# A change to a kernel

A Trainium2 kernel in Tile. Each change is traced through the code before it is run; then its result is given, and at the end why.

## The inputs

From the reference program:

~~~python
D_MODEL = 1024
BATCH = 1
SEQ = 512
DEPTH = 1
CHUNK = 64
RMS_EPS = 1e-6
N_BRANCHES = 3
GLA_HEADS = 4
GLA_DK = 128
GLA_DV = 128
GLA_GATE_RANK = 16
GLA_GATE_NORM = 16.0
GLA_KEY_W = GLA_HEADS * GLA_DK
GLA_VAL_W = GLA_HEADS * GLA_DV
ATT_HEADS = 8
ATT_HD = 64
ATT_W = ATT_HEADS * ATT_HD
ATT_LEFT_CHUNKS = 8
REL_MAX = 256
REL_SIZE = REL_MAX + CHUNK
GDN_HEADS = 4
GDN_DK = 128
GDN_DV = 128
GDN_KEY_W = GDN_HEADS * GDN_DK
GDN_VAL_W = GDN_HEADS * GDN_DV
GDN_CONV_CH = 2 * GDN_KEY_W + GDN_VAL_W
CONV_W = 4
FFN_HIDDEN = -(-(8 * D_MODEL) // (3 * 256)) * 256
IN_WIDTHS = (GLA_KEY_W, GLA_KEY_W, GLA_VAL_W, GLA_VAL_W, GLA_GATE_RANK,
             ATT_W, ATT_W, ATT_W,
             GDN_KEY_W, GDN_KEY_W, GDN_VAL_W, GDN_VAL_W, GDN_HEADS, GDN_HEADS,
             N_BRANCHES * D_MODEL)
IN_W = sum(IN_WIDTHS)
kernel_name = 'hybrid_gla_chunkattn_gdn_block'
F32 = jnp.float32
_first_inputs = setup_inputs
_narrow_inputs = setup_inputs
~~~

The reference program's inputs, by name, type and shape:

~~~text
x: float32 [1, 512, 1024]
mix_norm_g: float32 [1, 1024]
w_in: float32 [1, 1024, 8728]
gla_w_gate_up: float32 [1, 16, 512]
gla_b_gate: float32 [1, 512]
gla_norm_g: float32 [1, 128]
att_rel_bias: float32 [1, 8, 320]
gdn_conv_w: float32 [1, 4, 1536]
gdn_a_log: float32 [1, 4]
gdn_dt_bias: float32 [1, 4]
gdn_norm_g: float32 [1, 128]
w_branch_gla: float32 [1, 512, 1024]
w_branch_att: float32 [1, 512, 1024]
w_branch_gdn: float32 [1, 512, 1024]
w_out: float32 [1, 1024, 1024]
ffn_norm_g: float32 [1, 1024]
w_ffn_in: float32 [1, 1024, 5632]
w_ffn_out: float32 [1, 2816, 1024]
final_norm_g: float32 [1024]
~~~

## The kernel

This version passes the check below. Parts that the changes do not touch are left out, as marked.

~~~python
from contextlib import ExitStack
import numpy as np
import concourse.bass as bass
from concourse import mybir
F32 = mybir.dt.float32
F32R = mybir.dt.float32r
U32 = mybir.dt.uint32
AF = mybir.ActivationFunctionType
ALU = mybir.AluOpType
AX = mybir.AxisListType
PSUM = bass.MemoryType.PSUM
DRAM = bass.MemoryType.DRAM
P = 128
S = 512
D = 1024
KT = D // P
NT = S // P
H = 4
AH = 8
FH = 2816
FT = FH // P
EPS = 1e-6
NEG = -1e30
NU, ND, NTMP = 25, 16, 6
HP = 10000
LNEXP = "natural_log_exp_and_others"
C_BG, C_GLAG, C_GDNG, C_CONV, C_SGN, C_DT, C_AL, NPAR = 0, 4, 5, 6, 54, 55, 56, 57
def trunk(ctx, tc, a, out, dbg=None):
    nc = tc.nc
    dbg = dbg or {}
    def tap(name, ap):
        if name in dbg:
            nc.sync.dma_start(dbg[name], ap)
    cp = ctx.enter_context(tc.tile_pool(name="cp", bufs=1))
    wp = ctx.enter_context(tc.tile_pool(name="wp", bufs=3))
    up = ctx.enter_context(tc.tile_pool(name="up", bufs=NU))
    dp = ctx.enter_context(tc.tile_pool(name="dp", bufs=ND))
    tp = ctx.enter_context(tc.tile_pool(name="tp", bufs=NTMP))
    op = ctx.enter_context(tc.tile_pool(name="op", bufs=4))
    xp_ = ctx.enter_context(tc.tile_pool(name="xp", bufs=2))
    hp = ctx.enter_context(tc.tile_pool(name="hp", bufs=4))
    st = ctx.enter_context(tc.tile_pool(name="st", bufs=1))
    pb = ctx.enter_context(tc.tile_pool(name="pb", bufs=3, space=PSUM))
    pq = ctx.enter_context(tc.tile_pool(name="pq", bufs=5, space=PSUM))
    dr = ctx.enter_context(tc.tile_pool(name="dr", bufs=1, space=DRAM))
    cnt = [0]
    def nm(s):
        cnt[0] += 1
        return f"{s}_{cnt[0]}"
    def U(s, dt=F32):
        return up.tile([P, 512], dt, tag="u", name=nm(s))
    def DT(s, dt=F32):
        return dp.tile([P, 512], dt, tag="d", name=nm(s))
    def TT(s, dt=F32):
        return tp.tile([P, 512], dt, tag="t", name=nm(s))
    def XT_(s, tag, dt=F32):
        return xp_.tile([P, 512], dt, tag=tag, name=nm(s))
    def BIG(s):
        return pb.tile([P, 512], F32, tag="pb", name=nm(s))
    def SM(s):
        return pq.tile([P, 512], F32, tag="pq", name=nm(s))
    def h4(t):
        return t.rearrange("p (h n) -> p h n", n=128)
    V, A, G, T = nc.vector, nc.scalar, nc.gpsimd, nc.tensor
    def neg_abs(o, x):
        V.scalar_tensor_tensor(o, x, -1.0, x, op0=ALU.mult, op1=ALU.min)
    cst = cp.tile([P, 8 * P], F32, name="cst")
    nc.sync.dma_start(cst[:, 0:P], a["cst"][:, 0:P])
    ident = cst[:, 0:P]
    par = cp.tile([P, NPAR], F32, name="par")
    eps = cp.tile([P, 1], F32, name="eps")
    G.memset(eps, EPS)
    one = cp.tile([P, 1], F32, name="one")
    G.memset(one, 1.0)
    def bc_row(i):
        t = wp.tile([P, D], F32, tag="w", name=nm("gb"))
        src = a["gn"]
        nc.sync.dma_start(t, bass.AP(tensor=src.tensor, offset=src.offset + i * D, ap=[[0, P], [1, D]]))
        return t
    def load_w(src, n=1024):
        with tc.high_priority(offset=HP):
            raw = wp.tile([P, n], F32, tag="w", name=nm("w"))
            dst = raw if len(src.shape) == 2 else raw.rearrange("p (k c) -> p k c", c=src.shape[2])
            nc.sync.dma_start(dst, src)
            hi = wp.tile([P, n], F32R, tag="wh", name=nm("wh"), bufs=3)
            A.copy(hi, raw)
            lo = wp.tile([P, n], F32R, tag="wl", name=nm("wl"), bufs=3)
            V.tensor_tensor(lo, raw, hi.bitcast(F32), op=ALU.subtract)
        return hi, lo
    def mm3(ps, lh, ll, rh, rl, first, last):
        T.matmul(ps, lh, rh, start=first, stop=False)
        T.matmul(ps, lh, rl, start=False, stop=False)
        T.matmul(ps, ll, rh, start=False, stop=last)
    def preload(after):
        with tc.high_priority():
            p = A.preload_act_table_set(LNEXP)
        if after is not None:
            tc.add_manual_dep(p.ins, after.ins.name,
                              mybir.DependencyInfo(mybir.DependencyClass.NoSync, mybir.DependencyReason.DATA),
                              reason="act tables")
    def rsqrt(y, v):
        n = y.shape[1:]
        t = st.tile([P, 16], F32, tag="nw", name=nm("nw"), bufs=4)
        t = t[:, 0:int(np.prod(n))]
        if len(n) == 2:
            t = t.rearrange("p (a b) -> p a b", b=n[1])
        A.activation(t, v, AF.Ln)
        A.activation(y, t, AF.Exp, scale=-0.5)
        V.tensor_tensor(t, y, y, op=ALU.mult)
        V.tensor_tensor(t, t, v, op=ALU.mult)
        V.tensor_scalar(t, t, -0.5, 1.5, op0=ALU.mult, op1=ALU.add)
        V.tensor_tensor(y, y, t, op=ALU.mult)
    def rms_factor(xs):
        ss = st.tile([P, 2], F32, tag="ss", name=nm("ss"), bufs=4)
        for n in range(2):
            sq = TT("sq")
            A.activation(sq, xs[n], AF.Square, accum_out=ss[:, n:n + 1])
        V.tensor_tensor(ss[:, 0:1], ss[:, 0:1], ss[:, 1:2], op=ALU.add)
        V.tensor_scalar(ss[:, 0:1], ss[:, 0:1], 1.0 / D, EPS, op0=ALU.mult, op1=ALU.add)
        rsqrt(ss[:, 1:2], ss[:, 0:1])
        return ss[:, 1:2]
    def norm_T(xs, t, gb, hhi, hlo):
        rs = rms_factor(xs)
        for n in range(2):
            xn = TT("xn")
            V.scalar_tensor_tensor(xn, xs[n], rs, gb[:, 512 * n:512 * n + 512], op0=ALU.mult, op1=ALU.mult)
            ps = SM("nT")
            for k in range(4):
                T.transpose(ps[:, k * P:(k + 1) * P], xn[:, k * P:(k + 1) * P], ident)
            ph = h4(ps)
            A.copy(hhi[n][:, :, t * P:(t + 1) * P], ph)
            V.tensor_tensor(hlo[n][:, :, t * P:(t + 1) * P], ph,
                            hhi[n][:, :, t * P:(t + 1) * P].bitcast(F32), op=ALU.subtract)
    class HT:
        def __init__(self, s):
            self.h = [hp.tile([P, 4, S], F32R, tag="hT", name=nm(s + "h")) for _ in range(2)]
            self.l = [hp.tile([P, 4, S], F32R, tag="hT", name=nm(s + "l")) for _ in range(2)]
        def hi(self, k, sl=slice(None)):
            return self.h[k // 4][:, k % 4, sl]
        def lo(self, k, sl=slice(None)):
            return self.l[k // 4][:, k % 4, sl]
    preload(None)
    hT = HT("hT")
    xts = []
    for t in range(NT):
        xt = wp.tile([P, D], F32, tag="w", name=nm("x"))
# ... lines 147 to 151 left out
    smask = cp.tile([P, S], F32, name="smask")
    G.memset(smask, 1.0)
    G.memset(smask.rearrange("p (c n) -> p c n", n=P)[:, :, 0:1], 0.0)
    def pcol(i, sl=slice(None)):
        return par[sl, i:i + 1]
    def cs(c):
        return slice(c * P, (c + 1) * P)
    def bcn(t):
        return t.unsqueeze(2).to_broadcast([P, 4, P])
    def proj_T(src):
        wh, wl = load_w(src)
        ps = BIG("pj")
        for k in range(KT):
            mm3(ps, wh[:, cs(k)], wl[:, cs(k)], hT.hi(k), hT.lo(k), k == 0, k == KT - 1)
        return ps
    def proj_nat(i):
        outs = [U("val") for _ in range(NT)]
        for nh in range(2):
            w = [load_w(a["wv"][i, nh, kh]) for kh in range(2)]
            for tt in range(2):
                ps = BIG("pv")
                for t2 in range(2):
                    t = 2 * tt + t2
                    reg = ps[:, 256 * t2:256 * t2 + 256]
                    for k in range(KT):
                        wh, wl = w[k // 4]
                        r = slice((k % 4) * 256, (k % 4) * 256 + 256)
                        mm3(reg, hT.hi(k, cs(t)), hT.lo(k, cs(t)), wh[:, r], wl[:, r], k == 0, k == KT - 1)
                for t2 in range(2):
                    A.copy(outs[2 * tt + t2][:, 256 * nh:256 * nh + 256], ps[:, 256 * t2:256 * t2 + 256])
        return outs
    def gate_proj(base, s):
        r = []
        for i in range(2):
            z = op.tile([P, 2, S], F32, tag="o", name=nm(s))
            for h in range(2):
                ps = proj_T(a["wb"][base + 2 * i + h])
                A.copy(z[:, h, :], ps)
            preload(A.activation(z, z, AF.Silu))
            r += [z[:, 0, :], z[:, 1, :]]
        return r
    GQ, GK, GV, GZ, LR, LK, LQ, AQ, AK, MG = 0, 4, 8, 12, 16, 20, 24, 28, 32, 36
    gq, gk, gv = [], [], []
    for base, dst, cc in ((GK, gk, 4), (GV, gv, 8), (GQ, gq, 0)):
        for h in range(H):
            ps = proj_T(a["wb"][base + h])
# ... lines 198 to 212 left out
    lrs = U("lrs", F32R)[0:112]
# ... lines 214 to 216 left out
    negA = st.tile([8, 1], F32, name="negA")
# ... lines 218 to 222 left out
    V.tensor_scalar(ly, psl[R8], pcol(C_SGN, R8), pcol(C_DT, R8), op0=ALU.mult, op1=ALU.add)
    neg_abs(la, ly)
    A.activation(la, la, AF.Exp)
    A.activation(la, la, AF.Ln, bias=one[R8])
    V.scalar_tensor_tensor(la, ly, 0.0, la, op0=ALU.max, op1=ALU.add)
    V.tensor_scalar(la, la, negA, None, op0=ALU.mult)
    V.tensor_tensor_scan(gc, smask[R8], la, 0.0, op0=ALU.mult, op1=ALU.add)
# ... lines 230 to 241 left out
    def nat(s):
        return st.tile([P, H, NT], F32, name=s)
# ... lines 244 to 248 left out
    k2, q2, rs, bs, bb, nco, qe = nat("k2"), nat("q2"), nat("rs"), nat("bs"), nat("bb"), nat("nco"), nat("qe")
    def sumsq(ps, dst):
        sq = TT("sq")
        A.activation(sq, ps, AF.Square)
        V.tensor_reduce(dst, h4(sq), axis=AX.X, op=ALU.add)
    Ad = dr.tile([H, NT, P, P], F32, name="Ad")
    Td = dr.tile([2, H, NT, P, P], F32, name="Td")
    zero = TT("zero")
    G.memset(zero, 0.0)
    for i in range(2):
        for h in range(H):
            nc.gpsimd.dma_start(Td[i, h].rearrange("c i j -> i c j"), h4(zero))
    Ah, ATh = [], []
    for h in range(H):
        ps = SM("rb")
        T.matmul(ps, sel[:, h, :], gcs, start=True, stop=True)
        E = DT("E")
        V.tensor_tensor(h4(E), h4(ps), bcn(gcn[:, h, :]), op=ALU.subtract)
        V.tensor_copy(gl[:, h, :], h4(ps)[:, :, P - 1])
        eg = TT("eg")
        A.activation(eg, ps, AF.Exp)
        neg_abs(E, E)
        A.activation(E, E, AF.Exp)
        V.tensor_tensor(dj[:, h, :], gl[:, h, :], gcn[:, h, :], op=ALU.subtract)
        A.activation(dj[:, h, :], dj[:, h, :], AF.Exp)
        A.activation(egl[:, h, :], gl[:, h, :], AF.Exp)
        pk = SM("kT")
        for c in range(NT):
            T.transpose(pk[:, cs(c)], gk[h][:, cs(c)], ident)
        sumsq(pk, k2[:, h, :])
        ps = SM("qT")
        for c in range(NT):
            T.transpose(ps[:, cs(c)], gq[h][:, cs(c)], ident)
        sumsq(ps, q2[:, h, :])
        V.tensor_scalar(qe[:, h, :], q2[:, h, :], EPS, 128.0 * EPS, op0=ALU.add, op1=ALU.mult)
        V.tensor_scalar(k2[:, h, :], k2[:, h, :], EPS, None, op0=ALU.add)
        rsqrt(rs[:, h, :], k2[:, h, :])
# ... lines 286 to 288 left out
        Es = TT("Es")
        G.affine_select(h4(Es), h4(E), pattern=[[0, NT], [-1, P]], compare_op=ALU.is_gt, fill=0.0,
                        base=0, channel_multiplier=1)
        G.tensor_tensor(h4(Es), h4(Es), bcn(bb[:, h, :]), op=ALU.mult)
        G.affine_select(h4(E), h4(E), pattern=[[0, NT], [1, P]], compare_op=ALU.is_ge, fill=0.0,
                        base=0, channel_multiplier=-1)
        ps = SM("kk")
        for c in range(NT):
            T.matmul(ps[:, cs(c)], gk[h][:, cs(c)], gk[h][:, cs(c)], start=True, stop=True)
        am = DT("A")
        V.tensor_tensor(am, ps, Es, op=ALU.mult)
        nc.gpsimd.dma_start(Ad[h].rearrange("c i j -> i c j"), h4(am))
        Ah.append(am)
        ps = SM("qk")
        for c in range(NT):
            T.matmul(ps[:, cs(c)], gk[h][:, cs(c)], gq[h][:, cs(c)], start=True, stop=True)
        V.tensor_tensor(E, ps, E, op=ALU.mult)
        ATh.append(E)
        V.tensor_tensor(gq[h], gq[h], eg, op=ALU.mult)
        pv = SM("vT")
        for c in range(NT):
            T.transpose(pv[:, cs(c)], gv[h][:, cs(c)], ident)
        V.tensor_tensor(h4(gv[h]), h4(pv), bcn(bs[:, h, :]), op=ALU.mult)
    BK = wp.tile([P, D], F32, tag="w", name="BK").rearrange("p (i j) -> p i j", j=32)
    X = DT("X").rearrange("p (i j) -> p i j", j=16)
    TMP = TT("TMP")
    def dblk(t, b):
        r = t[:, :, 32 * b:32 * b + 32, 32 * b:32 * b + 32]
        return r.rearrange("h c i j -> (h c) i j")
    for b in range(4):
        for u in range(2):
            nc.gpsimd.dma_start(BK[64 * u + 16 * b:64 * u + 16 * b + 16], dblk(Ad, b))
    G.memset(X, 0.0)
    Xf = X.rearrange("p i j -> p (i j)")
    G.memset(Xf[0:64, 0:512:33], 1.0)
    G.memset(Xf[64:128, 16:512:33], 1.0)
    for j in range(31):
        n, w = 31 - j, j // 2 + 1
        tm = TMP[:, 0:n * w].rearrange("p (i j) -> p i j", j=w)
        V.tensor_tensor(tm, BK[:, j + 1:, j:j + 1].to_broadcast([P, n, w]),
                        X[:, j:j + 1, 0:w].to_broadcast([P, n, w]), op=ALU.mult)
        V.tensor_tensor(X[:, j + 1:, 0:w], X[:, j + 1:, 0:w], tm, op=ALU.subtract)
    XF = BK[0:64]
    V.tensor_copy(XF[:, :, 0:32:2], X[0:64])
    V.tensor_copy(XF[:, :, 1:32:2], X[64:128])
    XT = wp.tile([P, D], F32, tag="w", name="XT")[0:64].rearrange("p (i j) -> p i j", j=32)
    V.tensor_copy(XT.rearrange("p j i -> p i j"), XF)
    for b in range(4):
        nc.gpsimd.dma_start(dblk(Td[0], b), XF[16 * b:16 * b + 16])
        nc.gpsimd.dma_start(dblk(Td[1], b), XT[16 * b:16 * b + 16])
    Uh = []
    for h in range(H):
        Tt, Ut = DT("T"), DT("U")
        nc.gpsimd.dma_start(h4(Tt), Td[0, h].rearrange("c i j -> i c j"))
        nc.gpsimd.dma_start(h4(Ut), Td[1, h].rearrange("c i j -> i c j"))
        a4, t4, u4 = h4(Ah[h]), h4(Tt), h4(Ut)
        w1 = SM("w1")
        w1s = TT("w1s")
        for o in (0, 64):
            lo_, hi_ = slice(o, o + 32), slice(o + 32, o + 64)
            for c in range(NT):
                T.matmul(w1[lo_, 32 * c:32 * c + 32], a4[hi_, c, lo_], u4[hi_, c, hi_], start=True, stop=True,
                         tile_position=(o + 32, o))
            A.copy(w1s[lo_, 0:128], w1[lo_, 0:128])
        y1 = SM("y1")
        for o in (0, 64):
# ... lines 355 to 364 left out
        L, R = slice(0, 64), slice(64, 128)
# ... lines 366 to 369 left out
        w2s = TT("w2s")
        A.copy(w2s[L, 0:256], w2[L, 0:256])
        y2 = SM("y2")
        for c in range(NT):
# ... lines 374 to 376 left out
        Uh.append(Ut)
    zg = gate_proj(GZ, "zg")
    def head_out(ps, epsc, gcol, gate, mk):
        ss = st.tile([P, NT], F32, tag="hss", name=nm("hss"), bufs=4)
        f = st.tile([P, NT], F32, tag="hsf", name=nm("hsf"), bufs=4)
        sumsq(ps, ss)
        if epsc is None:
            V.tensor_scalar(ss, ss, 1.0 / 128, 128.0 * EPS, op0=ALU.mult, op1=ALU.add)
        else:
            V.scalar_tensor_tensor(ss, ss, 1.0 / 128, epsc, op0=ALU.mult, op1=ALU.add)
        rsqrt(f, ss)
        on = TT("on")
        V.tensor_tensor(h4(on), h4(ps), bcn(f), op=ALU.mult)
        pt = SM("oT")
        for c in range(NT):
            T.transpose(pt[:, cs(c)], on[:, cs(c)], ident)
        og = TT("og")
        V.scalar_tensor_tensor(og, pt, pcol(gcol), gate, op0=ALU.mult, op1=ALU.mult)
        oh, ol = mk("oh", F32R), mk("ol", F32R)
        A.copy(oh, og)
        V.tensor_tensor(ol, og, oh.bitcast(F32), op=ALU.subtract)
        return oh, ol
    def S1(s):
        return st.tile([P, P], F32, tag="S1", name=nm(s), bufs=8)
    o_gdn = []
    for h in range(H):
        vb = gv[h]
        pk = SM("kT")
# ... lines 405 to 409 left out
        for c in range(NT):
# ... lines 411 to 415 left out
            pn = SM("vn")
            T.matmul(pn[:, 0:P], Uh[h][:, cs(c)], vb[:, cs(c)], start=True, stop=True)
            A.copy(vb[:, cs(c)], pn[:, 0:P])
            if c < NT - 1:
                pu = SM("S")
                T.matmul(pu[:, 0:P], kn[:, cs(c)], vb[:, cs(c)], start=True, stop=True)
                Sn = S1("S")
# ... lines 423 to 427 left out
        po = SM("o")
# ... lines 429 to 432 left out
        o_gdn.append(head_out(po, qe[:, h, :], C_GDNG, zg[h], DT))
    tap("ogdn", o_gdn[0][0].bitcast(F32))
    tap("ogdnl", o_gdn[0][1].bitcast(F32))
    aq, ak = [], []
    for base, dst in ((AK, ak), (AQ, aq)):
        for i in range(4):
            ps = proj_T(a["wb"][base + i])
            o = U("aqk")
            A.copy(o, ps)
            dst.append(o)
    av = proj_nat(1)
    o_att = []
    for pr_ in range(4):
        te = []
        for hh in range(2):
# ... lines 448 to 451 left out
        oh, ol = U("oh", F32R), U("ol", F32R)
        for qb in range(NT):
            nk = P * (qb + 1)
            PT = []
            for hh in range(2):
# ... lines 457 to 459 left out
                L = TT("L")
                V.scalar_tensor_tensor(L[:, 0:nk], ps[:, 0:nk], 0.125, te[hh][:, 512 - nk:512],
                                       op0=ALU.mult, op1=ALU.add)
                mx = st.tile([P, 2], F32, tag="mx", name=nm("mx"), bufs=8)
# ... lines 464 to 467 left out
                pt = SM("pT")
                for kt in range(qb + 1):
                    T.transpose(pt[:, cs(kt)], L[:, cs(kt)], ident)
# ... lines 471 to 481 left out
        o_att.append((oh, ol))
    tap("oatt", o_att[0][0].bitcast(F32))
    tap("oattl", o_att[0][1].bitcast(F32))
    wgr = XT_("wgr", "toe")[0:112]
    nc.sync.dma_start(wgr, a["wgu"])
    wgh = U("wgh", F32R)[0:112]
    A.copy(wgh, wgr)
    V.tensor_tensor(wgh[96:112], wgr[96:112], wgh[96:112].bitcast(F32), op=ALU.subtract)
    lg, lk, lq = [], [], []
    for h in range(H):
        ps = SM("zg")
        T.matmul(ps, wgh[:, cs(h)], lrs, start=True, stop=True)
        e, m = TT("e"), U("g")
        V.tensor_scalar(e, ps, pcol(C_BG + h), None, op0=ALU.add)
        V.tensor_scalar(m, ps, pcol(C_BG + h), 0.0, op0=ALU.add, op1=ALU.min)
        neg_abs(e, e)
        A.activation(e, e, AF.Exp)
        A.activation(e, e, AF.Ln, bias=one)
        G.tensor_tensor(m, m, e, op=ALU.subtract)
        V.tensor_tensor_scan(m, smask, m, 0.0, op0=ALU.mult, op1=ALU.add)
        lg.append(m)
    lv = proj_nat(0)
    for h in range(H):
        for base, dst in ((LK, lk), (LQ, lq)):
            ps = proj_T(a["wb"][base + h])
            o = U("lqk")
            A.copy(o, ps)
            dst.append(o)
    rg = gate_proj(LR, "rg")
    I16 = 1.0 / 16.0
    o_gla = []
    for h in range(H):
        sc = XT_("sc", "sc")
        ps = SM("dg")
        for c in range(NT):
            T.matmul(ps[:, cs(c)], lk[h][:, cs(c)], lq[h][:, cs(c)], start=True, stop=True)
        V.tensor_tensor(h4(sc), h4(ps), ident.unsqueeze(1).to_broadcast([P, NT, P]), op=ALU.mult)
        for li in range(7):
# ... lines 520 to 522 left out
            def lvl(t):
                return t.rearrange("p (n s b) -> p n s b", s=2, b=b)
# ... lines 525 to 531 left out
            mask = cst[:, (1 + li) * P:(2 + li) * P].bitcast(U32).unsqueeze(1).to_broadcast([P, NT, P])
# ... lines 533 to 536 left out
        gvw = h4(lg[h])
        e = TT("eq")
        A.activation(e, lg[h], AF.Exp, scale=I16)
        x = TT("ek")
        G.tensor_tensor(h4(x), gvw[:, :, P - 1:P].to_broadcast([P, NT, P]), gvw, op=ALU.subtract)
        A.activation(x, x, AF.Exp, scale=I16)
        eg = st.tile([P, NT], F32, name=nm("legl"))
        V.tensor_copy(eg, h4(e)[:, :, P - 1])
        V.tensor_tensor(lq[h], lq[h], e, op=ALU.mult)
        V.tensor_tensor(lk[h], lk[h], x, op=ALU.mult)
        pk = SM("kT")
        for c in range(NT - 1):
            T.transpose(pk[:, cs(c)], lk[h][:, cs(c)], ident)
        kt = TT("lkn")
        A.copy(kt[:, 0:3 * P], pk[:, 0:3 * P])
        Sp = []
        for c in range(NT - 1):
            pu = SM("S")
            T.matmul(pu[:, 0:P], kt[:, cs(c)], lv[c][:, cs(h)], start=True, stop=True)
            Sn = S1("S")
# ... lines 557 to 561 left out
        po = SM("o")
# ... lines 563 to 566 left out
        o_gla.append(head_out(po, None, C_GLAG, rg[h], U))
    tap("ogla", o_gla[0][0].bitcast(F32))
    tap("oglal", o_gla[0][1].bitcast(F32))
    y = [None] * KT
    branches = [o_gdn, o_att, o_gla]
    def merge_gate(b, mb):
        z = op.tile([P, 2, S], F32, tag="o", name=nm("gate"))
        for i in range(2):
            ps = proj_T(a["wb"][MG + 8 * b + 2 * mb + i])
            A.copy(z[:, i, :], ps)
        preload(A.activation(z, z, AF.Sigmoid))
        return z
    def merge_branch(b, mb, z):
        w = load_w(a["wbr"][b, mb])
        for i in range(2):
            m = 2 * mb + i
            pr = BIG("br")
            for k in range(4):
                r = slice(i * 512 + k * P, i * 512 + (k + 1) * P)
                oh, ol = branches[b][k]
                mm3(pr, w[0][:, r], w[1][:, r], oh, ol, k == 0, k == 3)
            if b == 0:
                y[m] = DT("y")
                V.tensor_tensor(y[m], pr, z[:, i, :], op=ALU.mult)
            else:
                t = TT("yt")
                V.tensor_tensor(t, pr, z[:, i, :], op=ALU.mult)
                G.tensor_tensor(y[m], y[m], t, op=ALU.add)
    todo = [(b, mb) for b in range(3) for mb in range(4)]
    z = merge_gate(*todo[0])
    for i, (b, mb) in enumerate(todo):
        zn = merge_gate(*todo[i + 1]) if i + 1 < len(todo) else None
        merge_branch(b, mb, z)
        z = zn
    tap("y0", y[0])
    yh, yl = [], []
# ... lines 603 to 605 left out
        V.tensor_tensor(j, y[m], i.bitcast(F32), op=ALU.subtract)
        yh.append(i)
        yl.append(j)
    po = {}
# ... lines 610 to 612 left out
    KB = 6
    w = {}
    def out_mm(k, t, n):
        r = slice(512 * n, 512 * n + 512)
        mm3(po[t, n], yh[k][:, cs(t)], yl[k][:, cs(t)], w[k][0][:, r], w[k][1][:, r], k == 0, k == KT - 1)
# ... lines 618 to 626 left out
    for t in range(NT):
# ... lines 628 to 630 left out
        xt = [U("x2") for _ in range(2)]
        for n in range(2):
            r = slice(512 * n, 512 * n + 512)
            nc.sync.dma_start(xt[n], a["x"][cs(t), r])
            V.tensor_tensor(xt[n], po[t, n], xt[n], op=ALU.add)
# ... lines 636 to 641 left out
    def ffn_out(k, t, n, ps):
        if (k // 2, n) not in fw:
            src = a["wfo"][2 * (k // 2):2 * (k // 2) + 2, :, 512 * n:512 * n + 512].rearrange("k p c -> p k c")
            fw[k // 2, n] = load_w(src)
        wh, wl = fw[k // 2, n]
        hh, hl = hid[k]
        r = slice(512 * (k % 2), 512 * (k % 2) + 512)
        mm3(ps, hh[:, cs(t)], hl[:, cs(t)], wh[:, r], wl[:, r], k == 0, k == FT - 1)
    for m in range(FT):
# ... lines 651 to 659 left out
        V.tensor_tensor(s, s, pr[1], op=ALU.mult)
        if m < 4:
            ho = op.tile([P, 2, S], F32R, tag="o", name=nm("ho"))
# ... lines 663 to 670 left out
        V.tensor_tensor(hl, s, hh.bitcast(F32), op=ALU.subtract)
# ... lines 672 to 679 left out
        V.tensor_tensor(x2[t][0], acc[t], x2[t][0], op=ALU.add)
    acc = [(BIG if t < 3 else SM)("acc2") for t in range(NT)]
    KF = 18
# ... lines 683 to 688 left out
        V.tensor_tensor(x2[t][1], acc[t], x2[t][1], op=ALU.add)
# ... lines 690 to 701 left out
    (lq, lk, lv, lr, llr, aq, ak, av, gq, gk, gv, gz, ga, gbb, mg, _) = off
    def grp(c0, n):
        b = w[:, c0:c0 + n * P].reshape(KT, P, n, P)
        return b.transpose(2, 1, 0, 3).reshape(n, P, KT * P)
    r["wb"] = np.concatenate([grp(c, 4) for c in (gq, gk, gv, gz, lr, lk, lq, aq, ak)] + [grp(mg, 24)])
    def vgrp(c0):
        b = w[:, c0:c0 + 512].reshape(2, 4, P, 2, 256)
        return b.transpose(3, 0, 2, 1, 4).reshape(2, 2, P, 1024)
# ... lines 710 to 752 left out
def kernel(**inputs):
# ... lines 754 to 758 left out
    for name, v in pack(inputs).items():
        arrays[f"in_{name}"] = v
        args[name] = nc.dram_tensor(f"in_{name}", v.shape, mybir.dt.from_np(v.dtype), kind="ExternalInput").ap()
    out = nc.dram_tensor("out_0", (S, D), F32, kind="ExternalOutput").ap()
# ... lines 763 to 768 left out
~~~

## The check

Each version is built for the chip and then run in the instruction-level simulator with its race detector on. The run must end, and the outputs must be finite and agree with the reference within bounds. A version can fail by a data race, a semaphore race, a deadlock, NaN or inf, wrong values, a read of memory that it has not written, or a refusal by the build. The simulator fills memory that was never written with NaN and refuses most reads of bytes that still belong to an earlier tile. Tile gives a tile its slot at its first write; tiles of one tag take their slots in the order in which the code first writes them, while other ready work may be reordered; a deadlock over slots is found when the kernel is built.

## Change 1, to the kernel above

~~~diff
--- before.py
+++ after.py
@@ -21,7 +21,7 @@
 FT = FH // P
 EPS = 1e-6
 NEG = -1e30
-NU, ND, NTMP = 25, 16, 6
+NU, ND, NTMP = 29, 16, 6
 HP = 10000
 LNEXP = "natural_log_exp_and_others"
 C_BG, C_GLAG, C_GDNG, C_CONV, C_SGN, C_DT, C_AL, NPAR = 0, 4, 5, 6, 54, 55, 56, 57
@@ -82,9 +82,9 @@
             raw = wp.tile([P, n], F32, tag="w", name=nm("w"))
             dst = raw if len(src.shape) == 2 else raw.rearrange("p (k c) -> p k c", c=src.shape[2])
             nc.sync.dma_start(dst, src)
-            hi = wp.tile([P, n], F32R, tag="wh", name=nm("wh"), bufs=3)
+            hi = wp.tile([P, n], F32R, tag="wh", name=nm("wh"), bufs=2)
             A.copy(hi, raw)
-            lo = wp.tile([P, n], F32R, tag="wl", name=nm("wl"), bufs=3)
+            lo = wp.tile([P, n], F32R, tag="wl", name=nm("wl"), bufs=2)
             V.tensor_tensor(lo, raw, hi.bitcast(F32), op=ALU.subtract)
         return hi, lo
     def mm3(ps, lh, ll, rh, rl, first, last):
@@ -177,6 +177,7 @@
                         wh, wl = w[k // 4]
                         r = slice((k % 4) * 256, (k % 4) * 256 + 256)
                         mm3(reg, hT.hi(k, cs(t)), hT.lo(k, cs(t)), wh[:, r], wl[:, r], k == 0, k == KT - 1)
+                adv(GRP)
                 for t2 in range(2):
                     A.copy(outs[2 * tt + t2][:, 256 * nh:256 * nh + 256], ps[:, 256 * t2:256 * t2 + 256])
         return outs
@@ -187,10 +188,44 @@
             for h in range(2):
                 ps = proj_T(a["wb"][base + 2 * i + h])
                 A.copy(z[:, h, :], ps)
+                adv(GRP)
             preload(A.activation(z, z, AF.Silu))
             r += [z[:, 0, :], z[:, 1, :]]
         return r
     GQ, GK, GV, GZ, LR, LK, LQ, AQ, AK, MG = 0, 4, 8, 12, 16, 20, 24, 28, 32, 36
+    now = [0.0]
+    chains = []
+    def spawn(gen):
+        chains.append([now[0], gen])
+        return gen
+    def step(c):
+        try:
+            lat, pe = next(c[1])
+            c[0] += lat
+            now[0] += pe
+        except StopIteration:
+            chains.remove(c)
+    def adv(us):
+        now[0] += us
+        while True:
+            due = [c for c in chains if c[0] <= now[0]]
+            if not due:
+                return
+            step(min(due, key=lambda c: c[0]))
+    def drain(gen):
+        while any(c[1] is gen for c in chains):
+            c = min(chains, key=lambda c: c[0])
+            now[0] = max(now[0], c[0])
+            step(c)
+    def turns(gens):
+        gens = list(gens)
+        while gens:
+            for g in list(gens):
+                try:
+                    lat, pe = next(g)
+                    yield lat / len(gens), pe
+                except StopIteration:
+                    gens.remove(g)
     gq, gk, gv = [], [], []
     for base, dst, cc in ((GK, gk, 4), (GV, gv, 8), (GQ, gq, 0)):
         for h in range(H):
@@ -251,6 +286,31 @@
         sq = TT("sq")
         A.activation(sq, ps, AF.Square)
         V.tensor_reduce(dst, h4(sq), axis=AX.X, op=ALU.add)
+    def head_out(ps, epsc, gcol, gate, mk, dst, h):
+        ss = st.tile([P, NT], F32, tag="hss", name=nm("hss"), bufs=4)
+        f = st.tile([P, NT], F32, tag="hsf", name=nm("hsf"), bufs=4)
+        sumsq(ps, ss)
+        if epsc is None:
+            V.tensor_scalar(ss, ss, 1.0 / 128, 128.0 * EPS, op0=ALU.mult, op1=ALU.add)
+        else:
+            V.scalar_tensor_tensor(ss, ss, 1.0 / 128, epsc, op0=ALU.mult, op1=ALU.add)
+        rsqrt(f, ss)
+        yield 3.0, 0
+        on = TT("on")
+        V.tensor_tensor(h4(on), h4(ps), bcn(f), op=ALU.mult)
+        pt = SM("oT")
+        for c in range(NT):
+            T.transpose(pt[:, cs(c)], on[:, cs(c)], ident)
+        yield 1.2, 0.5
+        og = TT("og")
+        V.scalar_tensor_tensor(og, pt, pcol(gcol), gate, op0=ALU.mult, op1=ALU.mult)
+        oh, ol = mk("oh", F32R), mk("ol", F32R)
+        A.copy(oh, og)
+        V.tensor_tensor(ol, og, oh.bitcast(F32), op=ALU.subtract)
+        dst[h] = (oh, ol)
+        yield 1.5, 0
+    def S1(s):
+        return st.tile([P, P], F32, tag="S1", name=nm(s), bufs=8)
     Ad = dr.tile([H, NT, P, P], F32, name="Ad")
     Td = dr.tile([2, H, NT, P, P], F32, name="Td")
     zero = TT("zero")
@@ -258,8 +318,11 @@
     for i in range(2):
         for h in range(H):
             nc.gpsimd.dma_start(Td[i, h].rearrange("c i j -> i c j"), h4(zero))
-    Ah, ATh = [], []
-    for h in range(H):
+    Ah, ATh, Uh, zg, o_gdn = [None] * H, [None] * H, [None] * H, [], [None] * H
+    def dblk(t, b):
+        r = t[:, :, 32 * b:32 * b + 32, 32 * b:32 * b + 32]
+        return r.rearrange("h c i j -> (h c) i j")
+    def gdn_pre(h):
         ps = SM("rb")
         T.matmul(ps, sel[:, h, :], gcs, start=True, stop=True)
         E = DT("E")
@@ -267,80 +330,88 @@
         V.tensor_copy(gl[:, h, :], h4(ps)[:, :, P - 1])
         eg = TT("eg")
         A.activation(eg, ps, AF.Exp)
+        yield 1.2, 0.2
+        pk = SM("kT")
+        for c in range(NT):
+            T.transpose(pk[:, cs(c)], gk[h][:, cs(c)], ident)
+        sumsq(pk, k2[:, h, :])
         neg_abs(E, E)
         A.activation(E, E, AF.Exp)
+        yield 1.5, 0.5
+        pq2 = SM("qT")
+        for c in range(NT):
+            T.transpose(pq2[:, cs(c)], gq[h][:, cs(c)], ident)
+        sumsq(pq2, q2[:, h, :])
         V.tensor_tensor(dj[:, h, :], gl[:, h, :], gcn[:, h, :], op=ALU.subtract)
         A.activation(dj[:, h, :], dj[:, h, :], AF.Exp)
         A.activation(egl[:, h, :], gl[:, h, :], AF.Exp)
-        pk = SM("kT")
-        for c in range(NT):
-            T.transpose(pk[:, cs(c)], gk[h][:, cs(c)], ident)
-        sumsq(pk, k2[:, h, :])
-        ps = SM("qT")
-        for c in range(NT):
-            T.transpose(ps[:, cs(c)], gq[h][:, cs(c)], ident)
-        sumsq(ps, q2[:, h, :])
+        yield 1.5, 0.5
         V.tensor_scalar(qe[:, h, :], q2[:, h, :], EPS, 128.0 * EPS, op0=ALU.add, op1=ALU.mult)
         V.tensor_scalar(k2[:, h, :], k2[:, h, :], EPS, None, op0=ALU.add)
         rsqrt(rs[:, h, :], k2[:, h, :])
         V.tensor_tensor(bs[:, h, :], rs[:, h, :], beta[:, h, :], op=ALU.mult)
         V.tensor_tensor(bb[:, h, :], bs[:, h, :], rs[:, h, :], op=ALU.mult)
         V.scalar_tensor_tensor(nco[:, h, :], bb[:, h, :], -1.0, egc[:, h, :], op0=ALU.mult, op1=ALU.mult)
+        yield 2.0, 0
         Es = TT("Es")
         G.affine_select(h4(Es), h4(E), pattern=[[0, NT], [-1, P]], compare_op=ALU.is_gt, fill=0.0,
                         base=0, channel_multiplier=1)
         G.tensor_tensor(h4(Es), h4(Es), bcn(bb[:, h, :]), op=ALU.mult)
         G.affine_select(h4(E), h4(E), pattern=[[0, NT], [1, P]], compare_op=ALU.is_ge, fill=0.0,
                         base=0, channel_multiplier=-1)
-        ps = SM("kk")
-        for c in range(NT):
-            T.matmul(ps[:, cs(c)], gk[h][:, cs(c)], gk[h][:, cs(c)], start=True, stop=True)
+        pkk = SM("kk")
+        for c in range(NT):
+            T.matmul(pkk[:, cs(c)], gk[h][:, cs(c)], gk[h][:, cs(c)], start=True, stop=True)
         am = DT("A")
-        V.tensor_tensor(am, ps, Es, op=ALU.mult)
+        V.tensor_tensor(am, pkk, Es, op=ALU.mult)
         nc.gpsimd.dma_start(Ad[h].rearrange("c i j -> i c j"), h4(am))
-        Ah.append(am)
-        ps = SM("qk")
-        for c in range(NT):
-            T.matmul(ps[:, cs(c)], gk[h][:, cs(c)], gq[h][:, cs(c)], start=True, stop=True)
-        V.tensor_tensor(E, ps, E, op=ALU.mult)
-        ATh.append(E)
+        Ah[h] = am
+        yield 2.0, 0.9
+        pqk = SM("qk")
+        for c in range(NT):
+            T.matmul(pqk[:, cs(c)], gk[h][:, cs(c)], gq[h][:, cs(c)], start=True, stop=True)
+        V.tensor_tensor(E, pqk, E, op=ALU.mult)
+        ATh[h] = E
         V.tensor_tensor(gq[h], gq[h], eg, op=ALU.mult)
+        yield 1.5, 0.9
         pv = SM("vT")
         for c in range(NT):
             T.transpose(pv[:, cs(c)], gv[h][:, cs(c)], ident)
         V.tensor_tensor(h4(gv[h]), h4(pv), bcn(bs[:, h, :]), op=ALU.mult)
-    BK = wp.tile([P, D], F32, tag="w", name="BK").rearrange("p (i j) -> p i j", j=32)
-    X = DT("X").rearrange("p (i j) -> p i j", j=16)
-    TMP = TT("TMP")
-    def dblk(t, b):
-        r = t[:, :, 32 * b:32 * b + 32, 32 * b:32 * b + 32]
-        return r.rearrange("h c i j -> (h c) i j")
-    for b in range(4):
-        for u in range(2):
-            nc.gpsimd.dma_start(BK[64 * u + 16 * b:64 * u + 16 * b + 16], dblk(Ad, b))
-    G.memset(X, 0.0)
-    Xf = X.rearrange("p i j -> p (i j)")
-    G.memset(Xf[0:64, 0:512:33], 1.0)
-    G.memset(Xf[64:128, 16:512:33], 1.0)
-    for j in range(31):
-        n, w = 31 - j, j // 2 + 1
-        tm = TMP[:, 0:n * w].rearrange("p (i j) -> p i j", j=w)
-        V.tensor_tensor(tm, BK[:, j + 1:, j:j + 1].to_broadcast([P, n, w]),
-                        X[:, j:j + 1, 0:w].to_broadcast([P, n, w]), op=ALU.mult)
-        V.tensor_tensor(X[:, j + 1:, 0:w], X[:, j + 1:, 0:w], tm, op=ALU.subtract)
-    XF = BK[0:64]
-    V.tensor_copy(XF[:, :, 0:32:2], X[0:64])
-    V.tensor_copy(XF[:, :, 1:32:2], X[64:128])
-    XT = wp.tile([P, D], F32, tag="w", name="XT")[0:64].rearrange("p (i j) -> p i j", j=32)
-    V.tensor_copy(XT.rearrange("p j i -> p i j"), XF)
-    for b in range(4):
-        nc.gpsimd.dma_start(dblk(Td[0], b), XF[16 * b:16 * b + 16])
-        nc.gpsimd.dma_start(dblk(Td[1], b), XT[16 * b:16 * b + 16])
-    Uh = []
-    for h in range(H):
+        yield 1.0, 0.5
+    def gdn_inv():
+        BK = wp.tile([P, D], F32, tag="w", name="BK").rearrange("p (i j) -> p i j", j=32)
+        X = DT("X").rearrange("p (i j) -> p i j", j=16)
+        TMP = TT("TMP")
+        for b in range(4):
+            for u in range(2):
+                nc.gpsimd.dma_start(BK[64 * u + 16 * b:64 * u + 16 * b + 16], dblk(Ad, b))
+        G.memset(X, 0.0)
+        Xf = X.rearrange("p i j -> p (i j)")
+        G.memset(Xf[0:64, 0:512:33], 1.0)
+        G.memset(Xf[64:128, 16:512:33], 1.0)
+        yield 14.0, 0
+        for j in range(31):
+            n, w = 31 - j, j // 2 + 1
+            tm = TMP[:, 0:n * w].rearrange("p (i j) -> p i j", j=w)
+            V.tensor_tensor(tm, BK[:, j + 1:, j:j + 1].to_broadcast([P, n, w]),
+                            X[:, j:j + 1, 0:w].to_broadcast([P, n, w]), op=ALU.mult)
+            V.tensor_tensor(X[:, j + 1:, 0:w], X[:, j + 1:, 0:w], tm, op=ALU.subtract)
+            yield 0.5, 0
+        XF = BK[0:64]
+        V.tensor_copy(XF[:, :, 0:32:2], X[0:64])
+        V.tensor_copy(XF[:, :, 1:32:2], X[64:128])
+        XT = wp.tile([P, D], F32, tag="w", name="XT")[0:64].rearrange("p (i j) -> p i j", j=32)
+        V.tensor_copy(XT.rearrange("p j i -> p i j"), XF)
+        for b in range(4):
+            nc.gpsimd.dma_start(dblk(Td[0], b), XF[16 * b:16 * b + 16])
+            nc.gpsimd.dma_start(dblk(Td[1], b), XT[16 * b:16 * b + 16])
+        yield 12.0, 0
+    def gdn_lvl(h):
         Tt, Ut = DT("T"), DT("U")
         nc.gpsimd.dma_start(h4(Tt), Td[0, h].rearrange("c i j -> i c j"))
         nc.gpsimd.dma_start(h4(Ut), Td[1, h].rearrange("c i j -> i c j"))
+        yield 4.0, 0
         a4, t4, u4 = h4(Ah[h]), h4(Tt), h4(Ut)
         w1 = SM("w1")
         w1s = TT("w1s")
@@ -350,6 +421,7 @@
                 T.matmul(w1[lo_, 32 * c:32 * c + 32], a4[hi_, c, lo_], u4[hi_, c, hi_], start=True, stop=True,
                          tile_position=(o + 32, o))
             A.copy(w1s[lo_, 0:128], w1[lo_, 0:128])
+        yield 1.5, 0.5
         y1 = SM("y1")
         for o in (0, 64):
             lo_, hi_ = slice(o, o + 32), slice(o + 32, o + 64)
@@ -362,6 +434,7 @@
                             op0=ALU.mult)
             V.tensor_scalar(t4[hi_, :, lo_], y1[hi_, 0:128].rearrange("p (h n) -> p h n", n=32), -1.0, None,
                             op0=ALU.mult)
+        yield 2.0, 0.8
         L, R = slice(0, 64), slice(64, 128)
         w2 = SM("w2")
         for c in range(NT):
@@ -369,37 +442,15 @@
                      tile_position=(64, 0))
         w2s = TT("w2s")
         A.copy(w2s[L, 0:256], w2[L, 0:256])
+        yield 1.5, 0.5
         y2 = SM("y2")
         for c in range(NT):
             T.matmul(y2[L, 64 * c:64 * c + 64], t4[L, c, L], w2s[L, 64 * c:64 * c + 64], start=True, stop=True,
                      tile_position=(0, 0))
         V.tensor_scalar(u4[L, :, R], y2[L, 0:256].rearrange("p (h n) -> p h n", n=64), -1.0, None, op0=ALU.mult)
-        Uh.append(Ut)
-    zg = gate_proj(GZ, "zg")
-    def head_out(ps, epsc, gcol, gate, mk):
-        ss = st.tile([P, NT], F32, tag="hss", name=nm("hss"), bufs=4)
-        f = st.tile([P, NT], F32, tag="hsf", name=nm("hsf"), bufs=4)
-        sumsq(ps, ss)
-        if epsc is None:
-            V.tensor_scalar(ss, ss, 1.0 / 128, 128.0 * EPS, op0=ALU.mult, op1=ALU.add)
-        else:
-            V.scalar_tensor_tensor(ss, ss, 1.0 / 128, epsc, op0=ALU.mult, op1=ALU.add)
-        rsqrt(f, ss)
-        on = TT("on")
-        V.tensor_tensor(h4(on), h4(ps), bcn(f), op=ALU.mult)
-        pt = SM("oT")
-        for c in range(NT):
-            T.transpose(pt[:, cs(c)], on[:, cs(c)], ident)
-        og = TT("og")
-        V.scalar_tensor_tensor(og, pt, pcol(gcol), gate, op0=ALU.mult, op1=ALU.mult)
-        oh, ol = mk("oh", F32R), mk("ol", F32R)
-        A.copy(oh, og)
-        V.tensor_tensor(ol, og, oh.bitcast(F32), op=ALU.subtract)
-        return oh, ol
-    def S1(s):
-        return st.tile([P, P], F32, tag="S1", name=nm(s), bufs=8)
-    o_gdn = []
-    for h in range(H):
+        Uh[h] = Ut
+        yield 1.5, 0.5
+    def gdn_rec(h):
         vb = gv[h]
         pk = SM("kT")
         for c in range(NT - 1):
@@ -407,42 +458,42 @@
         kn = TT("kn")
         V.tensor_tensor(h4(kn)[:, 0:3], h4(pk)[:, 0:3], dj[:, h, 0:3].unsqueeze(2).to_broadcast([P, 3, P]), op=ALU.mult)
         Sp = []
+        St = DT("S")
         for c in range(NT):
             if c > 0:
                 pp = SM("kS")
                 T.matmul(pp[:, 0:P], gk[h][:, cs(c)], Sp[-1], start=True, stop=True)
                 V.scalar_tensor_tensor(vb[:, cs(c)], pp[:, 0:P], nco[:, h, c:c + 1], vb[:, cs(c)],
                                        op0=ALU.mult, op1=ALU.add)
+                yield 1.0, 0.2
             pn = SM("vn")
             T.matmul(pn[:, 0:P], Uh[h][:, cs(c)], vb[:, cs(c)], start=True, stop=True)
             A.copy(vb[:, cs(c)], pn[:, 0:P])
+            yield 1.0, 0.2
             if c < NT - 1:
                 pu = SM("S")
                 T.matmul(pu[:, 0:P], kn[:, cs(c)], vb[:, cs(c)], start=True, stop=True)
-                Sn = S1("S")
+                Sn = St[:, cs(c)]
                 if c == 0:
                     V.tensor_copy(Sn, pu[:, 0:P])
                 else:
                     V.scalar_tensor_tensor(Sn, Sp[-1], egl[:, h, c:c + 1], pu[:, 0:P], op0=ALU.mult, op1=ALU.add)
                 Sp.append(Sn)
+                yield 1.0, 0.2
         po = SM("o")
         for c in range(NT):
             if c > 0:
                 T.matmul(po[:, cs(c)], gq[h][:, cs(c)], Sp[c - 1], start=True, stop=False)
             T.matmul(po[:, cs(c)], ATh[h][:, cs(c)], vb[:, cs(c)], start=c == 0, stop=True)
-        o_gdn.append(head_out(po, qe[:, h, :], C_GDNG, zg[h], DT))
-    tap("ogdn", o_gdn[0][0].bitcast(F32))
-    tap("ogdnl", o_gdn[0][1].bitcast(F32))
-    aq, ak = [], []
-    for base, dst in ((AK, ak), (AQ, aq)):
-        for i in range(4):
-            ps = proj_T(a["wb"][base + i])
-            o = U("aqk")
-            A.copy(o, ps)
-            dst.append(o)
-    av = proj_nat(1)
-    o_att = []
-    for pr_ in range(4):
+        yield 1.0, 1.5
+        yield from head_out(po, qe[:, h, :], C_GDNG, zg[h], DT, o_gdn, h)
+    def gdn_chain():
+        yield from turns([gdn_pre(h) for h in range(H)])
+        yield from gdn_inv()
+        yield from turns([gdn_lvl(h) for h in range(H)])
+        yield from turns([gdn_rec(h) for h in range(H)])
+    aq, ak, av, o_att = [], [], [], [None] * 4
+    def att_pair(pr_):
         te = []
         for hh in range(2):
             t = XT_("toe", "toe")
@@ -452,7 +503,7 @@
         oh, ol = U("oh", F32R), U("ol", F32R)
         for qb in range(NT):
             nk = P * (qb + 1)
-            PT = []
+            Ls, PT = [], []
             for hh in range(2):
                 rows = slice(64 * hh, 64 * hh + 64)
                 ps = SM("sc")
@@ -465,9 +516,12 @@
                 A.activation(L[:, 0:nk], L[:, 0:nk], AF.Exp, bias=mx[:, 0:1], accum_out=mx[:, 1:2])
                 V.reciprocal(mx[:, 1:2], mx[:, 1:2])
                 V.tensor_scalar(L[:, 0:nk], L[:, 0:nk], mx[:, 1:2], None, op0=ALU.mult)
+                Ls.append(L)
+                yield 0.5 + 0.4 * (qb + 1), 0.22 * (qb + 1)
+            for hh in range(2):
                 pt = SM("pT")
                 for kt in range(qb + 1):
-                    T.transpose(pt[:, cs(kt)], L[:, cs(kt)], ident)
+                    T.transpose(pt[:, cs(kt)], Ls[hh][:, cs(kt)], ident)
                 p_ = XT_("PT", "pt")
                 A.copy(p_[:, 0:nk], pt[:, 0:nk])
                 PT.append(p_)
@@ -479,38 +533,34 @@
                              start=kt == 0, stop=kt == qb, tile_position=(0, 64 * hh))
             A.copy(oh[:, cs(qb)], po[:, 0:P])
             V.tensor_tensor(ol[:, cs(qb)], po[:, 0:P], oh[:, cs(qb)].bitcast(F32), op=ALU.subtract)
-        o_att.append((oh, ol))
-    tap("oatt", o_att[0][0].bitcast(F32))
-    tap("oattl", o_att[0][1].bitcast(F32))
-    wgr = XT_("wgr", "toe")[0:112]
-    nc.sync.dma_start(wgr, a["wgu"])
-    wgh = U("wgh", F32R)[0:112]
-    A.copy(wgh, wgr)
-    V.tensor_tensor(wgh[96:112], wgr[96:112], wgh[96:112].bitcast(F32), op=ALU.subtract)
-    lg, lk, lq = [], [], []
-    for h in range(H):
-        ps = SM("zg")
-        T.matmul(ps, wgh[:, cs(h)], lrs, start=True, stop=True)
-        e, m = TT("e"), U("g")
-        V.tensor_scalar(e, ps, pcol(C_BG + h), None, op0=ALU.add)
-        V.tensor_scalar(m, ps, pcol(C_BG + h), 0.0, op0=ALU.add, op1=ALU.min)
-        neg_abs(e, e)
-        A.activation(e, e, AF.Exp)
-        A.activation(e, e, AF.Ln, bias=one)
-        G.tensor_tensor(m, m, e, op=ALU.subtract)
-        V.tensor_tensor_scan(m, smask, m, 0.0, op0=ALU.mult, op1=ALU.add)
-        lg.append(m)
-    lv = proj_nat(0)
-    for h in range(H):
-        for base, dst in ((LK, lk), (LQ, lq)):
-            ps = proj_T(a["wb"][base + h])
-            o = U("lqk")
-            A.copy(o, ps)
-            dst.append(o)
-    rg = gate_proj(LR, "rg")
+            yield 0.5, 0.5 * (qb + 1)
+        o_att[pr_] = (oh, ol)
+    def att_chain():
+        for p_ in range(4):
+            yield from att_pair(p_)
+    lg, lk, lq, lv, rg, o_gla = [], [], [], [], [], [None] * H
     I16 = 1.0 / 16.0
-    o_gla = []
-    for h in range(H):
+    def gla_decay():
+        wgr = XT_("wgr", "toe")[0:112]
+        nc.sync.dma_start(wgr, a["wgu"])
+        wgh = U("wgh", F32R)[0:112]
+        A.copy(wgh, wgr)
+        V.tensor_tensor(wgh[96:112], wgr[96:112], wgh[96:112].bitcast(F32), op=ALU.subtract)
+        for h in range(H):
+            m = U("g")
+            ps = SM("zg")
+            T.matmul(ps, wgh[:, cs(h)], lrs, start=True, stop=True)
+            e = TT("e")
+            V.tensor_scalar(e, ps, pcol(C_BG + h), None, op0=ALU.add)
+            V.tensor_scalar(m, ps, pcol(C_BG + h), 0.0, op0=ALU.add, op1=ALU.min)
+            neg_abs(e, e)
+            A.activation(e, e, AF.Exp)
+            A.activation(e, e, AF.Ln, bias=one)
+            G.tensor_tensor(m, m, e, op=ALU.subtract)
+            V.tensor_tensor_scan(m, smask, m, 0.0, op0=ALU.mult, op1=ALU.add)
+            lg.append(m)
+            yield 4.0, 0.2
+    def gla_head(h):
         sc = XT_("sc", "sc")
         ps = SM("dg")
         for c in range(NT):
@@ -529,11 +579,13 @@
             A.activation(x, x, AF.Exp, scale=I16)
             V.tensor_tensor(xv[:, :, 0, :], xv[:, :, 0, :], kv[:, :, 0, :], op=ALU.mult)
             V.tensor_tensor(xv[:, :, 1, :], xv[:, :, 1, :], qv[:, :, 1, :], op=ALU.mult)
+            yield 1.0, 0
             mask = cst[:, (1 + li) * P:(2 + li) * P].bitcast(U32).unsqueeze(1).to_broadcast([P, NT, P])
             ps = SM("lv")
             for c in range(NT):
                 T.matmul(ps[:, cs(c)], x[:, cs(c)], x[:, cs(c)], start=True, stop=True)
             V.copy_predicated(h4(sc), mask, h4(ps))
+            yield 1.0, 0.9
         gvw = h4(lg[h])
         e = TT("eq")
         A.activation(e, lg[h], AF.Exp, scale=I16)
@@ -544,29 +596,60 @@
         V.tensor_copy(eg, h4(e)[:, :, P - 1])
         V.tensor_tensor(lq[h], lq[h], e, op=ALU.mult)
         V.tensor_tensor(lk[h], lk[h], x, op=ALU.mult)
+        yield 2.0, 0
         pk = SM("kT")
         for c in range(NT - 1):
             T.transpose(pk[:, cs(c)], lk[h][:, cs(c)], ident)
         kt = TT("lkn")
         A.copy(kt[:, 0:3 * P], pk[:, 0:3 * P])
+        yield 1.0, 0.4
         Sp = []
+        St = st.tile([P, 3 * P], F32, tag="S3", name=nm("S"), bufs=2)
         for c in range(NT - 1):
             pu = SM("S")
             T.matmul(pu[:, 0:P], kt[:, cs(c)], lv[c][:, cs(h)], start=True, stop=True)
-            Sn = S1("S")
+            Sn = St[:, cs(c)]
             if c == 0:
                 V.tensor_copy(Sn, pu[:, 0:P])
             else:
                 V.scalar_tensor_tensor(Sn, Sp[-1], eg[:, c:c + 1], pu[:, 0:P], op0=ALU.mult, op1=ALU.add)
             Sp.append(Sn)
+        yield 1.5, 0.7
         po = SM("o")
         for c in range(NT):
             if c > 0:
                 T.matmul(po[:, cs(c)], lq[h][:, cs(c)], Sp[c - 1], start=True, stop=False)
             T.matmul(po[:, cs(c)], sc[:, cs(c)], lv[c][:, cs(h)], start=c == 0, stop=True)
-        o_gla.append(head_out(po, None, C_GLAG, rg[h], U))
-    tap("ogla", o_gla[0][0].bitcast(F32))
-    tap("oglal", o_gla[0][1].bitcast(F32))
+        yield 1.0, 1.5
+        yield from head_out(po, None, C_GLAG, rg[h], U, o_gla, h)
+    def gla_chain():
+        yield from turns([gla_head(0), gla_head(1)])
+        yield from turns([gla_head(2), gla_head(3)])
+    GRP = 5.2
+    cg = spawn(gdn_chain())
+    zg += gate_proj(GZ, "zg")
+    for base, dst in ((AK, ak), (AQ, aq)):
+        for i in range(4):
+            ps = proj_T(a["wb"][base + i])
+            o = U("aqk")
+            A.copy(o, ps)
+            dst.append(o)
+            adv(GRP)
+    av += proj_nat(1)
+    cd = spawn(gla_decay())
+    drain(cg)
+    ca = spawn(att_chain())
+    lv += proj_nat(0)
+    drain(cd)
+    for h in range(H):
+        for base, dst in ((LK, lk), (LQ, lq)):
+            ps = proj_T(a["wb"][base + h])
+            o = U("lqk")
+            A.copy(o, ps)
+            dst.append(o)
+            adv(GRP)
+    rg += gate_proj(LR, "rg")
+    cl = spawn(gla_chain())
     y = [None] * KT
     branches = [o_gdn, o_att, o_gla]
     def merge_gate(b, mb):
@@ -574,6 +657,7 @@
         for i in range(2):
             ps = proj_T(a["wb"][MG + 8 * b + 2 * mb + i])
             A.copy(z[:, i, :], ps)
+            adv(GRP)
         preload(A.activation(z, z, AF.Sigmoid))
         return z
     def merge_branch(b, mb, z):
@@ -592,13 +676,19 @@
                 t = TT("yt")
                 V.tensor_tensor(t, pr, z[:, i, :], op=ALU.mult)
                 G.tensor_tensor(y[m], y[m], t, op=ALU.add)
+            adv(GRP / 2)
     todo = [(b, mb) for b in range(3) for mb in range(4)]
+    ends = [cg, ca, cl]
     z = merge_gate(*todo[0])
     for i, (b, mb) in enumerate(todo):
         zn = merge_gate(*todo[i + 1]) if i + 1 < len(todo) else None
+        drain(ends[b])
         merge_branch(b, mb, z)
         z = zn
     tap("y0", y[0])
+    for n_, o_ in (("ogdn", o_gdn), ("oatt", o_att), ("ogla", o_gla)):
+        tap(n_, o_[0][0].bitcast(F32))
+        tap(n_ + "l", o_[0][1].bitcast(F32))
     yh, yl = [], []
     for m in range(KT):
         i, j = U("yh", F32R), U("yl", F32R)
@@ -631,8 +721,9 @@
         xt = [U("x2") for _ in range(2)]
         for n in range(2):
             r = slice(512 * n, 512 * n + 512)
-            nc.sync.dma_start(xt[n], a["x"][cs(t), r])
-            V.tensor_tensor(xt[n], po[t, n], xt[n], op=ALU.add)
+            xr = XT_("xr", "toe")
+            nc.sync.dma_start(xr, a["x"][cs(t), r])
+            V.tensor_tensor(xt[n], po[t, n], xr, op=ALU.add)
         x2.append(xt)
         norm_T(xt, t, gb, h2.h, h2.l)
     tap("x2", x2[0][0])
~~~

### Trace

1. Hunks in order.
- `NU` 25 to 29: tag `u` gains four slots of 2 KiB per partition.
- `load_w`: tags `wh`, `wl` go from 3 to 2 slots of 4 KiB.
- `adv(GRP)` enters `proj_nat` and `gate_proj`; `spawn`, `step`, `adv`, `drain`, `turns` order the tracing only.
- `head_out` becomes a generator; `ps` (`pq`) and `f` cross yields.
- `gdn_pre`, `gdn_inv`, `gdn_lvl`, `gdn_rec` become generators, all but `gdn_inv` with four heads in `turns`: tags `t` (6), `d` (16), `pq` (5), `w` (3). New `St = DT("S")`.
- `att_pair` keeps two `L` in `Ls`; `gla_decay` and `gla_head` become generators; new tag `S3`, [P, 384], 2 slots.
- The driver interleaves the chains with the projections; `drain(ends[b])` precedes `merge_branch`.
- `xr` in tag `toe` takes the load of `x`.

2. SBUF growth. `u` adds 8192 B, `wh` and `wl` give back 8192 B, `S3` adds 2 × 1536 B, and the printed users of `S1` (8 × 512 B) are gone. The net is about -1 KiB per partition, so space is not at stake. `GRP` is assigned before the first `gate_proj` call.

3. The slot rule. Tiles of one tag are first written in traced order, and a slot returns after the tile's last access. A first write blocks for good if every live tile of its tag has a reader that depends on that write or on a later first write of the same tag. `turns` advances the four heads one segment each per round.

4. Tag `t` in `gdn_pre`. Round 1 writes `eg` four times: 4 live. Rounds 2 and 3 add one `sq` at a time. Round 5 adds `Es`, read by `V.tensor_tensor(am, pkk, Es, ...)` in its own segment. The peak is 5 of 6, and round 6 reads `eg`. This fits.

5. Tag `d` up to `gdn_lvl`. `E` ×4 and `A` ×4 make 8. `X` is a ninth and ends at the copies into `XF`. `Tt`, `Ut` ×4 make 16 of 16. The printed reads of `a4` and `t4` end inside `gdn_lvl`, leaving `ATh` and `Uh`: 8. `St` ×4 gives 12. `po` in round 11 is the last reader of `ATh` and `St`, so `oh`, `ol` find room. The count is exact at its peak, provided no left-out line holds a `d` tile there.

6. Tags `w`, `wh`, `wl`. `BK` holds one `w` slot through 31 trips; two remain for `raw`, which `hi` and `lo` release. `proj_nat` needs both pairs of `w = [load_w(...) for kh in range(2)]` at once: 2 of 2. The next pair waits for matmuls that need only `hT` and a `BIG` tile. `XT` needs one more `w` slot, and an earlier `raw` frees without depending on `XT`. No cycle forms here. The `w[k]` loads around `KB = 6` and `fw` are left out and are not judged.

7. `gdn_lvl` tags. `w1s` ×4 cross one yield and are consumed in round 3; `w2s` ×4 likewise. `gla_decay` may add one `e`, read within its segment. `w1`, `y1`, `w2`, `y2` are read inside their segments. At most 5 of 6 in `t`.

8. `gdn_rec`, tag `t`. Round 1 writes `kn` ×4. The yields run: `vn0`, `S0`, `kS1`, `vn1`, `S1`, `kS2`, `vn2`, `S2`, `kS3`, `vn3`, then `po` in round 11. `kn` is last read by `pu` at c = 2, round 8. Round 12 uses `sq` one at a time, round 13 writes `on`, read by its own transposes, round 14 writes `og`. Tag `t` is not the limit.

9. `gdn_rec`, tag `pq`, five banks. Rounds 1 to 10 read each `SM` tile within its segment. Does `head_out` with four heads fit?
- Round 11: `po = SM("o")` for h = 0..3. Four banks are live, each still to be read by `V.tensor_tensor(h4(on), h4(ps), bcn(f), ...)`.
- Round 12: `sumsq`, `rsqrt`; no new bank.
- Round 13, h = 0: `on0` reads `po0`, `pt0` takes the fifth bank. `pt0` is read only in round 14.
- h = 1: `on1` releases `po1`, and `pt1` takes the bank of `po0` or `po1`. Each head frees a `po` before writing `pt`.
The live count stays at 4 or 5, and `on` needs a `t` slot, not a bank. It closes. `f` and `ss` have 4 slots for 4 heads.

10. Is `zg[h]` defined when `head_out(po, ..., zg[h], ...)` is called? `gate_proj` advances 4 × 5.2 plus PE time, about 21 to 35. The chain clock passes `gdn_pre` (about 10.7), 14.0, 15.5, 12.0 and 10.5 before `gdn_rec`, and `zg +=` completes long before round 11. Defined.

11. Tag `o`, 4 slots. `zg` takes 2 and is released by round 14 of `gdn_rec`, drained at `drain(cg)`. `rg` takes 2 and is held until `head_out` of GLA; `rg[2]`, `rg[3]` until the chain's end. `merge_gate(*todo[0])` and `zn` take the other 2. At i = 0, `zn` is written, then `merge_branch` reads `z`. At i = 1 the third gate needs the slot of the first, whose readers need `load_w(a["wbr"][0, 0])` and `BIG("br")`, both traced earlier. Live: `rg` 2 plus 2 gates, which fits on every trip.

12. Tag `u`, 29 slots. During `gdn_rec`: `gq`, `gk`, `gv` (12, if those left-out tiles are `U`), `lrs` 1, `ak`, `aq` 8, `av` 4 make 25. `gla_decay`, spawned before `drain(cg)`, runs interleaved: `wgh` 26, `m0` 27, `m1` 28, `m2` 29. `m3` is the 30th. It waits for a GDN tile to end; `gk[h]` ends at `kS3`, round 9. Do those readers depend on `m3`? The segment of `m3` writes `SM("zg")` and `TT("e")` first and holds them, since `V.tensor_scalar(m, ps, ...)` blocks. That pins one bank and one `t` slot; `kn` ×4 plus `e` is 5 of 6, and four banks remain for the rounds. GDN first writes no `u` tile here, so it proceeds and frees `gk`. The wait resolves. The allocation of `gq`, `gk`, `gv` is left out.

13. After `drain(cg)`: `lrs`, `wgh` ending, `ak`, `aq`, `av` 12, `lg` 4, `lv` 4, `lk`, `lq` 8 make 28, plus `oh`, `ol` per attention pair. The attention chain's latencies sum to about 14 per pair, 56 in all. `proj_nat(0)` advances 20.8 plus PE time (0.94 × 10 = 9.4 per pair), so about two pairs finish before `lk0`; each frees `aq`, `ak` as it adds two. Pair 3 ends within the first few of the eight projections, freeing `av`. At that point 12 + 2 + 8 + a few stays under 29. GLA then holds `o_att` 8, `lg`, `lv`, `lk`, `lq` 16, total 24, and each head frees `lg`, `lk`, `lq` before `oh`, `ol`.

14. Remaining places. `toe` (2): `wgr` is read at once by two instructions before `te` needs both slots. `Ls` holds 2 of `t`. `gla_head` pairs match `sc` 2 and `S3` 2; `St[:, cs(c)]` for c = 0..2 spans 384 columns, each written before its read. `xr` is loaded before the add, which has one PSUM input. In `d`, `o_gdn` 8 plus `y` 8 is 16, as before. PE groups on `po` stay inside one segment.

15. Weighing. No certain fault follows from the printed lines. The tightest places are `d` at 16 of 16, the 30th `u` tile and the two-slot `wh`/`wl` in the partly printed tail; a miss there would be a deadlock at build. The riskiest new access is `m3`, closed by the release of `gk[h]` after `T.matmul(pp[:, 0:P], gk[h][:, cs(c)], Sp[-1], ...)` at c = 3. The forecast is a pass with real deadlock risk.

Verdict before the run: it passes the check (chance of passing: 50 in 100).

### Result

The version passed the check.

## Why change 1 passed

A near version deadlocked:

~~~text
DeadlockException: Deadlock detected!
Tile S_288_1745 (needed by I-1746, InstTensorScalarPtr from kernel.py::481) is waiting for a slot of tag 'S1' of pool 'st' (bufs=8); all of that tag's slots are held by S_256_1665, S_258_1669, S_260_1673, S_262_1677, S_272_1705, S_274_1709, S_276_1713, S_278_1717.
Tile toe_452_2571 (needed by I-2572, InstDMACopy from kernel.py::501) is waiting for a slot of tag 'toe' of pool 'xp' (bufs=2); all of that tag's slots are held by toe_394_2331, toe_395_2334.
Tile pv_576_3005 (needed by I-3006, InstMatmult from kernel.py::91) is waiting for a slot of tag 'pb' of pool 'pb' (bufs=3); all of that tag's slots are held by pv_388_2266, pv_446_2497, pv_524_2789.
[cut]
~~~

From that version to this one:

~~~diff
--- before.py
+++ after.py
@@ -312,6 +312,4 @@
     def S1(s):
         return st.tile([P, P], F32, tag="S1", name=nm(s), bufs=8)
-    def S1(s):
-        return st.tile([P, P], F32, tag="S1", name=nm(s), bufs=8)
     Ad = dr.tile([H, NT, P, P], F32, name="Ad")
     Td = dr.tile([2, H, NT, P, P], F32, name="Td")
@@ -461,4 +459,5 @@
         V.tensor_tensor(h4(kn)[:, 0:3], h4(pk)[:, 0:3], dj[:, h, 0:3].unsqueeze(2).to_broadcast([P, 3, P]), op=ALU.mult)
         Sp = []
+        St = DT("S")
         for c in range(NT):
             if c > 0:
@@ -475,5 +474,5 @@
                 pu = SM("S")
                 T.matmul(pu[:, 0:P], kn[:, cs(c)], vb[:, cs(c)], start=True, stop=True)
-                Sn = S1("S")
+                Sn = St[:, cs(c)]
                 if c == 0:
                     V.tensor_copy(Sn, pu[:, 0:P])
@@ -606,8 +605,9 @@
         yield 1.0, 0.4
         Sp = []
+        St = st.tile([P, 3 * P], F32, tag="S3", name=nm("S"), bufs=2)
         for c in range(NT - 1):
             pu = SM("S")
             T.matmul(pu[:, 0:P], kt[:, cs(c)], lv[c][:, cs(h)], start=True, stop=True)
-            Sn = S1("S")
+            Sn = St[:, cs(c)]
             if c == 0:
                 V.tensor_copy(Sn, pu[:, 0:P])
~~~

The passing kernel runs the GDN heads one after another, so three `S1("S")` tiles per head fit in `bufs=8`. This change runs four `gdn_rec` heads in `turns`. Every state in `Sp` stays live until `T.matmul(po[:, cs(c)], gq[h][:, cs(c)], Sp[c - 1], ...)`, so four heads hold 4 × 3 = 12 states.

The near version kept `Sn = S1("S")`. Its message shows `S_288_1745` waiting for tag `S1` with eight holders, which matches c = 0 and c = 1 of four heads. The waiting tile is head 0's state at c = 2: line 481 is the `scalar_tensor_tensor` into `Sn` in `gdn_rec`, and the name counter runs from 278 through four `kS`, four `vn` and one `pu` tile to 288. A slot returns only when a head's `po` matmuls read its states. `po` is a `pq` tile traced after head 0's `kS` tile at c = 3, whose first write reads the waiting state, and tiles of one tag are first written in traced order. The `toe` and `pb` waits likely follow from this stall.

The rule comes from the code and the message: a tag needs as many slots as tiles live at once. `St = DT("S")` keeps it: one `d` tile per head, with `Sn = St[:, cs(c)]`. Tag `d` then holds `ATh` 4, `Uh` 4 and `St` 4, 12 of 16. A deadlock found at build gives no program; the pass itself is a simulator result.

On a chip. No chip run of this version is shown, and a pass in the simulator leaves that open.

The trace in hindsight. The forecast was right. Step 5 decided it by counting `St` ×4 to 12 of 16; step 2 noted only for space that the users of `S1` are gone, and the trace never counted 12 states against its 8 slots.

Step 10 holds: each round adds four quarters of a latency, and 1.2+1.5+1.5+2.0+2.0+1.5+1.0 = 10.7. Step 12 is false in tracing `gla_decay` interleaved with `gdn_rec`. Each `step` also adds its PE time to `now`, so the GDN chain's clock leads its own PE time by at most 42.2, and the ninth `adv(GRP)` (46.8, after the first `aq` projection) traces the chain to its end, before `av` and before `spawn(gla_decay())`. In traced order `m3` is therefore not a 30th live `u` tile, which also removes that risk from step 15 and the added `e` from step 7; `gla_decay` interleaves with the attention chain instead. Step 13's sum 12+4+4+8 = 28 holds with `lrs` and `wgh` left out as ending. The step is false in "about two pairs finish before `lk0`" and in placing the end of pair 3 among the eight projections: a pair costs 14 - 9.4 = 4.6 net, so the 20.8 of `proj_nat(0)` covers all four pairs. Its "about 14 per pair" holds (12+2).

Steps 5, 6 and 12 rested on left-out lines. The result shows that 16 slots of `d`, 29 of `u` and two-slot `wh`/`wl` suffice for the build and simulator; it does not give the peak counts.

To carry over. When serial per-head loops become interleaved generators, multiply each head's tiles that live across yields by the number of heads in `turns` and compare with that tag's `bufs`.
